# A change to a kernel

A Trainium2 kernel in raw Bass. Each change is traced through the code before it is run; then its result is given, and at the end why.

## The inputs

From the reference program:

~~~python
D_MODEL = 1024
BATCH = 1
SEQ = 256
DEPTH = 1
A_HEADS = 4
A_HEAD_DIM = 128
IDX_HEADS = 8
IDX_DIM = 64
TOPK_MAX = 256
B_HEADS = 4
B_KEY_DIM = 128
B_VAL_DIM = 128
B_CHUNK = 64
C_HEADS = 4
C_Q_RANK = 384
C_KV_RANK = 256
C_NOPE = 128
C_ROPE = 64
C_V = 128
ROPE_THETA = 10000.0
REL_BUCKETS = 32
REL_MAX_DIST = 128
D_FF = -(-8 * D_MODEL // (3 * 256)) * 256
QBLOCK = 128
EPS = 1e-6
N_BRANCH = 3
NEG_BIG = -1e30
LB_FLOOR = 1e-30
A_WIDTH = A_HEADS * A_HEAD_DIM
B_WIDTH = B_HEADS * B_VAL_DIM
C_WIDTH = C_HEADS * C_V
IN_SPLITS = (A_HEADS * A_HEAD_DIM, A_HEAD_DIM, A_HEAD_DIM,
             IDX_HEADS * IDX_DIM, IDX_DIM, IDX_HEADS,
             B_HEADS * B_KEY_DIM, B_HEADS * B_KEY_DIM,
             B_HEADS * B_VAL_DIM, B_HEADS * B_VAL_DIM,
             C_Q_RANK, C_KV_RANK, C_ROPE,
             N_BRANCH * D_MODEL)
IN_COLS = sum(IN_SPLITS)
PLE_DIM = 256
HEAD_DIM = 64
FOX_HEADS = 8
SB_HEADS = 8
FOX_WIDTH = FOX_HEADS * HEAD_DIM
D_FF_2 = 2816
def setup_inputs(seed=0):
    out = dict(first_inputs(seed))
    for name, value in second_inputs(seed + 1).items():
        if name != "x":
            out[name + "_2"] = value
    return out
def setup_inputs(seed=0):
    import zlib
    import numpy as np
    out = dict(_drawn_inputs(seed))
    spreads = {}
    factors = {'mla_q_norm': 8.0,
     'mla_kv_norm': 8.0,
     'hgrn_out_norm': 8.0,
     'attn_norm': 3.34,
     'ffn_norm': 5.05,
     'final_norm': 2.706,
     'ffn1_norm_2': 2.786,
     'forget_bias_2': 45.888,
     'q_norm_2': 8.0,
     'k_norm_2': 8.0,
     'ffn2_norm_2': 3.329,
     'ple_norm_2': 54.144}
    for name, (base, spread) in spreads.items():
        noise = np.random.default_rng([zlib.crc32(name.encode()), seed]).standard_normal(out[name].shape)
        drawn = base * np.exp(spread * noise) if base else spread * noise
        out[name] = __import__('jax').numpy.asarray(drawn.astype(out[name].dtype))
    for name, factor in factors.items():
        out[name] = (out[name] * factor).astype(out[name].dtype)
    return out
~~~

## The kernel

This version passes the check below. Parts that the changes do not touch are left out, as marked.

~~~python
from contextlib import ExitStack
import numpy as np
import concourse.bass as bass
from concourse import mybir
F32 = mybir.dt.float32
F32R = mybir.dt.float32r
I32 = mybir.dt.int32
ACT = mybir.ActivationFunctionType
ALU = mybir.AluOpType
AX = mybir.AxisListType
P = 128
T = 256
NT = T // P
D = 1024
KD = D // P
FF = 2816
KF = FF // P
A_H, B_H, C_H = 4, 4, 4
IDX_H, IDX_D = 8, 64
TOPK = 64
CHUNK = 64
# ... lines 22 to 29 left out
SLOT = 4 * FVL
HALF_SPLIT = 2
C_ID, C_ONE, C_ONE64, C_SWAP, C_CM, C_SCM, C_S01, C_TRI, C_LEV = 0, 128, 256, 384, 512, 768, 1024, 1280, 1536
LEVELS = (0, 1, 2, 4, 8, 16, 32, 64)
# ... lines 34 to 77 left out
def stream_plan():
    tiles, first = [], {}
    def add(name, n, cols, half):
        first[name] = len(tiles)
        tiles.extend((name, i, cols, half) for i in range(n))
# ... lines 83 to 109 left out
TILES, FIRST = stream_plan()
BLOCKS, ENDS = {}, {}
# ... lines 112 to 128 left out
        BLOCKS[name] = n
# ... lines 130 to 136 left out
def order_of_work():
    o, tile = [], [0]
    def tiles(n):
        for _ in range(n):
            o.append(("tile", tile[0]))
            tile[0] += 1
    def steps(*names):
        o.extend(("step", s) for s in names)
# ... lines 145 to 148 left out
    steps("norm0", "tables")
# ... lines 150 to 167 left out
    tiles(1); steps("mla_t1", "level_e7", "lev6")
    tiles(1); steps("mla_o", "level_e8", "lev7")
    tiles(1); steps("far")
# ... lines 171 to 177 stand in the diff
    steps("norm2", "norm3")
    phase("w_gu1", KF); phase("w_dn1", 16)
    steps("norm4")
# ... lines 181 to 185 left out
    tiles(1); steps("fox_t01", "fox_o0", "sb_s01")
    tiles(1); steps("fox_s10", "sb_t01", "sb_o0")
    tiles(1); steps("fox_t10", "fox_s11", "sb_s10")
# ... lines 189 to 195 stand in the diff
    steps("norm6", "split_p")
    tiles(5)
    assert tile[0] == len(TILES), tile
    return o
ORDER = order_of_work()
def area_turns(uses):
    taken = [s for kind, s in ORDER if kind == "step" and uses(s)]
    return {s: n for n, s in enumerate(taken)}
# ... lines 204 to 209 left out
TURN_A, TURN_T = area_turns(takes_a), area_turns(takes_t)
NORMS = [s for k, s in ORDER if s in [f"norm{i}" for i in range(7)]]
def build(nc, a, out_t):
    with ExitStack() as ctx:
        sems = {}
        def S(name):
            if name not in sems:
                sems[name] = ctx.enter_context(nc.semaphore(name))
            return sems[name]
# ... lines 219 to 227 left out
        hs = fixed("hs", (KD, 2 * T), F32R)
        raw = fixed("raw", (2, SLOT))
        whi = fixed("whi", (2, SLOT), F32R)
        wlo = fixed("wlo", (2, SLOT), F32R)
        tmp = fixed("tmp", (4, T))
# ... lines 233 to 236 left out
        sq = at("sq", (KD, T), hs_off)
# ... lines 238 to 240 left out
        def arena(name, off, shape, dt=F32):
            assert base + 4 * (off + int(np.prod(shape))) <= nc.sbuf_usable_end, name
            return at(name, shape, base + 4 * off, dt)
        ident = con[:, C_ID:C_ID + P]
        ones = con[:, C_ONE:C_ONE + P]
# ... lines 246 to 271 left out
        mixed1 = arena("mixed1", 12288, (KD, T))
# ... lines 273 to 305 left out
        nsq = arena("nsq", 24848, (3, T))
        nrm = arena("nrm", 25616, (T,))
        nval = arena("nval", 25872, (3, T))
# ... lines 309 to 314 stand in the diff
        sbuf = arena("sbuf", 12288, (2, T))
        hbuf = arena("hbuf", 12800, (2, T))
        dsum = arena("dsum", 13312, (2, T))
# ... lines 318 to 322 left out
        osplit2 = [arena(f"osplit2_{n}", 10240 + 2048 * i, (4, 2 * T), F32R) for i, n in enumerate(("fox", "sb"))]
        mixed2 = arena("mixed2", 14336, (KD, T))
# ... lines 325 to 349 left out
        acc = [ctx.enter_context(nc.psum_tensor(f"acc{i}", [P, 512], F32)) for i in range(4)]
        area_a = ctx.enter_context(nc.psum_tensor("area_a", [P, 4, T], F32))
        area_t = ctx.enter_context(nc.psum_tensor("area_t", [P, 4, T], F32))
# ... lines 353 to 356 left out
        def cols(h):
            return slice(64 * (h % 2), 64 * (h % 2) + 64)
# ... lines 359 to 361 left out
        def causal(tt, c0):
            return con[:, c0 + (P if tt == 0 else 0):c0 + T]
        def free_value(g):
            if g in DONE_AFTER:
                return "block_done", DONE_AFTER[g]
            return "part_done", PARTS.index(g) + 1
# ... lines 368 to 377 stand in the diff
            sp.dma_start(x[:], a["xT"].rearrange("k p t -> p k t")).then_inc(S("x_loaded"), 16)
            sp.dma_start(con[:], a["consts"]).then_inc(S("con_loaded"), 16)
            sp.dma_start(vec[:], a["vecs"]).then_inc(S("con_loaded"), 16)
            sp.dma_start(posi[:], a["pos"].partition_broadcast(P)).then_inc(S("con_loaded"), 16)
            sp.dma_start(post[:], a["pos"].rearrange("(i p) -> p i", p=P),
                         allow_slow_non_contiguous=True).then_inc(S("con_loaded"), 16)
            sp.dma_start(relb[:], a["rel_bias"].partition_broadcast(P)).then_inc(S("con_loaded"), 16)
            def load(src, slot, n, lo_needed):
                if lo_needed is not None:
                    sp.wait_ge(S("w_lo"), lo_needed)
                sp.dma_start(raw[:, slot, 0:n], src).then_inc(S(f"w_loaded{slot}"), 16)
            def load_run(name, count):
                g0 = FIRST[name]
# ... lines 391 to 395 left out
            for g, (name, i, n, _) in enumerate(TILES):
                if name[2:4] in ("gu", "dn"):
# ... lines 398 to 400 left out
                    if name == "w_gu0" and i == KF - 1:
                        sp.wait_ge(S("block_freed"), BLOCKS["gu0"] + 1)
                        sp.dma_start(fb[:], a["forget_bias"].partition_broadcast(P)).then_inc(S("fb_loaded"), 16)
                    if name == "w_gu2" and i == KF - 1:
                        sp.wait_ge(S("block_freed"), BLOCKS["gu2"] + 1)
# ... lines 406 to 413 left out
        def _(pe):
            def mm(out, w, m, start, stop):
                return nc.tensor.matmul(out, w, m, start=start, stop=stop, skip_group_check=True)
            def block_t(slot, c0, n_k, n, h, k0=0, first=True, last=True):
                bank = acc[n % 4]
                for k in range(n_k):
                    c = c0 + k * P
                    hi = (bank[:, :], whi[:, slot, c:c + P], h[:, k0 + k, :])
                    lo = (bank[:, 0:T], wlo[:, slot, c:c + P], h[:, k0 + k, 0:T])
                    begin, end = first and k == 0, last and k == n_k - 1
                    if end:
                        mm(*lo, False, False)
                        m = mm(*hi, begin, True)
                    else:
                        mm(*hi, begin, False)
                        m = mm(*lo, False, False)
                return m
            def block_n(slot, c0, pitch, width, n_k, n, h, tt, k0=0, first=True, last=True):
                out = acc[n % 4][:, 0:width]
                for k in range(n_k):
                    c = c0 + k * pitch
                    hi_t = h[:, k0 + k, P * tt:P * tt + P]
                    lo_t = h[:, k0 + k, T + P * tt:T + P * tt + P]
                    mm(out, hi_t, whi[:, slot, c:c + width], first and k == 0, False)
                    mm(out, hi_t, wlo[:, slot, c:c + width], False, False)
                    m = mm(out, lo_t, whi[:, slot, c:c + width], False, last and k == n_k - 1)
# ... lines 440 to 445 stand in the diff
            def mixer_split(name, branch):
                if (name, branch) == ("w_up1", 1):
                    pe.wait_ge(S("hgrn_split"), 1)
                else:
                    last = {"w_up1": ("dsa_o", None, "mla_o"), "w_up2": ("fox_o1", "sb_o1")}[name][branch]
                    pe.wait_ge(S("a_freed"), TURN_A[last] + 1)
            def tile(g):
                name, i, _, _ = TILES[g]
                slot = g % 2
                first_of = {"w_projT_a": (BLOCKS["kpe_ik"], 2), "w_projT_b": (BLOCKS["projT_b"], 2),
                            "w_projT_c": (BLOCKS["bq"], 2), "w_projT_d": (BLOCKS["bg"], 2),
# ... lines 457 to 463 stand in the diff
                        bank_free(n)
                        half_ready(g, b)
                        block_t(slot, b * KD * P, KD, n, hs).then_inc(S("block_done"), 1)
                elif name in ("w_up1", "w_up2"):
                    n0, src = (BLOCKS["up1"], osplit) if name == "w_up1" else (BLOCKS["up2"], osplit2)
                    if i % 2 == 0:
                        mixer_split(name, i // 2)
                    for b in range(4):
                        n = n0 + 4 * i + b
                        bank_free(n)
                        half_ready(g, b // 2)
                        block_t(slot, b * 4 * P, 4, n, src[i // 2]).then_inc(S("block_done"), 1)
                elif name == "w_avw":
                    n0 = BLOCKS["avw"]
                    bank_free(n0 + 1)
                    for half in range(2):
                        half_ready(g, half)
                        for tt in range(NT):
                            m = block_n(slot, half * 4 * AVW, AVW, AVW, 4, n0 + tt, hs, tt, 4 * half,
                                        half == 0, half == 1)
                            if half:
                                m.then_inc(S("block_done"), 1)
                elif name in ("w_bi", "w_sv"):
                    n0 = BLOCKS[name[2:]]
# ... lines 488 to 498 left out
                elif name == "w_fvl":
                    n0 = BLOCKS["fvl"]
# ... lines 501 to 513 left out
                elif name == "w_qb":
                    if i == 0:
                        pe.wait_ge(S("cq_split"), 3)
                    for b in range(3):
# ... lines 518 to 520 left out
                        block_t(slot, b * 3 * P, 3, n, cqs).then_inc(S("block_done"), 1)
                elif name == "w_kvb":
                    pe.wait_ge(S("ckv_split"), 2)
                    for b in range(4):
# ... lines 525 to 527 left out
                        block_t(slot, b * 2 * P, 2, n, ckvs).then_inc(S("block_done"), 1)
                    half_ready(g, 1)
                    for tt in range(NT):
                        n = BLOCKS["kv_c"] + 4 + tt
                        bank_free(n)
                        block_n(slot, 1024, 512, 512, 2, n, ckvs, tt).then_inc(S("block_done"), 1)
                elif name == "w_pp":
                    pe.wait_ge(S("p_split"), 2)
                    for b in range(KD):
                        n = BLOCKS["pgp"] + 8 + b
                        bank_free(n)
                        half_ready(g, b // 4)
                        block_t(slot, b * 2 * P, 2, n, ps).then_inc(S("block_done"), 1)
                else:
# ... lines 542 to 548 stand in the diff
                            pe.wait_ge(S("w_lo"), i * 4 + (2 * (g0 + j) + b + 1))
                            block_t((g0 + j) % 2, b * KD * P, KD, n0 + 2 * j + b, hs).then_inc(S("block_done"), 1)
            def down(f):
                g0, n0 = FIRST[f"w_dn{f}"], BLOCKS[f"dn{f}"]
                half = KF // 2
                pe.wait_ge(S("hid_lo"), KF * (f + 1))
                with pe.Fori(0, 2) as i:
                    for o in range(4):
                        n, g = n0 + o, g0 + 2 * o
                        pe.wait_ge(S("block_freed"), i * 4 + (n - 3))
                        for part in range(2):
                            pe.wait_ge(S("w_lo"), i * 16 + (2 * (g + part) + 1))
                            block_t((g + part) % 2, 0, 6, n, hid, half * part, part == 0, False)
                            pe.wait_ge(S("w_lo"), i * 16 + (2 * (g + part) + 2))
                            m = block_t((g + part) % 2, 6 * P, 5, n, hid, half * part + 6, False, part == 1)
                            m.then_inc(S("block_done" if part else "part_done"), 1)
            def have(*blocks):
                pe.wait_ge(S("block_freed"), max(blocks) + 1)
            def take(step):
                if step in TURN_A and TURN_A[step]:
                    pe.wait_ge(S("a_freed"), TURN_A[step])
                return area_a
            def take_t(step):
                if TURN_T[step]:
                    pe.wait_ge(S("t_freed"), TURN_T[step])
                return area_t
            flat = lambda v: v.rearrange("p a b -> p (a b)")
# ... lines 576 to 587 left out
            def transposes(step, probs, tt, tag, turn):
# ... lines 589 to 594 left out
                m.then_inc(S("t_full"), 1)
            def level(step):
                lv = int(step[3:])
                pe.wait_ge(S("level_e"), lv + 1)
                o = take(step) if step in TURN_A else take_t(step)
                for h in range(B_H):
                    for tt in range(NT):
                        at_ = slice(T * h + P * tt, T * h + P * tt + P)
                        if lv == 0:
                            w, m_ = hk[:, at_], flat(bq)[:, at_]
                        else:
                            w = m_ = he[lv % 2][:, at_]
                        m = mm(o[:, h, queries(tt)], w, m_, True, True)
# ... lines 608 to 624 stand in the diff
                    o = take(name)
                    for j in range(4):
                        h = 4 * hg + HEAD_OF_SLOT[j]
                        m = mm(o[:, j, 0:keys(tt)], iq[cols(h), h // 2, queries(tt)], ik[cols(h), 0:keys(tt)],
# ... lines 629 to 641 left out
                elif name in ("norm_cq", "norm_ckv"):
# ... lines 643 to 647 left out
                    m.then_inc(S("t_full"), 1)
# ... lines 649 to 774 left out
        def _(act):
            def fn(out, in_, f, **kw):
                return nc.scalar.activation(out, in_, f, **kw)
# ... lines 778 to 782 left out
            flat = lambda v: v.rearrange("p a b -> p (a b)")
            def split_high(g, half):
                if g >= len(TILES):
                    return
                _, _, n, mid = TILES[g]
                if half == 0:
                    act.wait_ge(S(f"w_loaded{g % 2}"), 16 * (g // 2 + 1))
                    if g >= 2:
                        s, v = free_value(g - 2)
# ... lines 792 to 801 stand in the diff
                           scale=RESIDUAL.get(n, (0, 1.0))[1]).then_inc(S("half_copied"), 1)
                split_high(g + 1, 1)
                if g == FIRST["w_pg"] + 3:
                    act.wait_ge(S("block_freed"), BLOCKS["pgp"] + 8)
# ... lines 806 to 855 stand in the diff
                    hs_high(name, "h_value", KD * HS_NORMS.index(name), lambda k: tmp[:, k % 4, :])
            def exps(tag, sc, p, tt, n):
                neg, sums, _ = softmax_columns(tag)
# ... lines 859 to 863 left out
            def turned(step, tag, tt, pt0, pt1):
                act.wait_ge(S("t_full"), TURN_T[step] + 1)
                t = flat(area_t)
# ... lines 867 to 870 left out
            def out_high(step, dst):
                act.wait_ge(S("a_full"), TURN_A[step] + 1)
                n = dst.shape[1]
                fn(dst, area_a[:, 0:n, :], ACT.Copy).then_inc(S("mix_hi"), 1)
# ... lines 875 to 880 left out
            def step(name):
# ... lines 882 to 900 left out
                elif name in ("norm_cq", "norm_ckv"):
                    q = name == "norm_cq"
                    n, src = (3, cq) if q else (2, ckv)
# ... lines 904 to 920 left out
                elif name == "decay":
# ... lines 922 to 934 left out
                    fn(hk[:], flat(bf[:, :, :]), ACT.Sigmoid, scale=-1.0).then_inc(S("key_sig"), 1)
# ... lines 936 to 940 left out
                elif name == "hgrn_n":
                    act.wait_ge(S("t_full"), TURN_T[name] + 1)
                    rms_factor(hx[1][:], flat(area_t), P, "t_freed")
                    act.wait_ge(S("block_freed"), BLOCKS["bg"] + 4)
                    fn(hx[0][:], flat(bg[:, :, :]), ACT.Silu).then_inc(S("hgrn_gate"), 1)
# ... lines 946 to 948 left out
                elif name == "hgrn_o":
                    act.wait_ge(S("a_full"), TURN_A[name] + 1)
                    fn(hx[0][:], flat(area_a), ACT.Square).then_inc(S("hgrn_squares"), 1)
                elif name == "gate_sigmoid1":
                    for b in range(3):
                        act.wait_ge(S("block_freed"), BLOCKS["gates1"] + 24)
                        v = flat(gates[:, 8 * b:8 * b + 8, :])
                        fn(v, v, ACT.Sigmoid).then_inc(S("gates_on"), 1)
                elif name == "gate_sigmoid2":
                    for b in range(2):
                        act.wait_ge(S("block_freed"), BLOCKS["gates2"] + 16)
                        v = flat(gates2[:, 8 * b:8 * b + 8, :])
                        fn(v, v, ACT.Sigmoid).then_inc(S("gates_on"), 1)
# ... lines 962 to 968 stand in the diff
                    act.wait_ge(S("block_freed"), BLOCKS["qk2"] + (4 if q else 8))
                    if not q:
                        act.wait_ge(S("fox_normed"), 1)
                    fn(n2sq[:, :, :], src, ACT.Square).then_inc(S("fox_squares"), 1)
                    act.wait_ge(S("t_full"), TURN_T[name] + 1)
                    rms_factor(flat(n2r[:, :, :]), flat(area_t), HD, "t_freed")
                elif name == "forget":
                    act.wait_ge(S("block_freed"), BLOCKS["fvl"] + 4)
                    link(fn(flog2[:], flat(flog[:, :, :]), ACT.Abs))
                    log1p_exp(flog2[:], "forget_log")
                    act.wait_ge(S("t_full"), TURN_T[name] + 1)
# ... lines 980 to 1001 left out
                    hg = int(name[-1])
                    out_high(name, osplit2[0 if name[0] == "f" else 1][:, 2 * hg:2 * hg + 2, 0:T])
# ... lines 1004 to 1010 stand in the diff
                if kind == "tile":
                    tile(what)
                elif kind == "step":
                    step(what)
# ... lines 1015 to 1019 left out
        def _(dve):
            v = nc.vector
            flat = lambda w: w.rearrange("p a b -> p (a b)")
# ... lines 1023 to 1027 left out
            def split_low(g, half):
                if g >= len(TILES):
                    return
                _, _, n, mid = TILES[g]
                dve.wait_ge(S("w_hi"), 2 * g + half + 1)
                c = slice(0, mid) if half == 0 else slice(mid, n)
                v.tensor_tensor(wlo[:, g % 2, c], raw[:, g % 2, c], whi[:, g % 2, c].bitcast(F32), ALU.subtract)\
                    .then_inc(S("w_lo"), 1)
            halves = [0]
            def read_block(n):
# ... lines 1038 to 1057 left out
                    v.tensor_tensor(SUM_DEST[n], bank, t, ALU.add).then_inc(S("block_freed"), 1)
                elif n - BLOCKS["avw"] in (0, 1):
                    tt = n - BLOCKS["avw"]
                    v.tensor_copy(av[:, tt, :], bank[:, 0:P])
                    v.tensor_copy(iw[:, tt, :], bank[:, P:AVW]).then_inc(S("block_freed"), 1)
                elif n - BLOCKS["fvl"] in (2, 3):
                    dve.wait_ge(S("fb_loaded"), 16)
                    v.tensor_tensor(flog[:, n - BLOCKS["fvl"] - 2, :], bank[:, 0:FOX_H], fb[:], ALU.add)\
                        .then_inc(S("block_freed"), 1)
                else:
                    for name, buf, first in (("bi", bi, 0), ("kv_c", vc, 4), ("fvl", fv, 0), ("sv", sv, 0)):
                        if n - BLOCKS[name] - first in (0, 1):
                            v.tensor_copy(buf[:, n - BLOCKS[name] - first, :], bank[:, :])\
                                .then_inc(S("block_freed"), 1)
# ... lines 1072 to 1074 left out
                if n >= BLOCKS["pgp"] + 8:
                    k = n - BLOCKS["pgp"] - 8
                    dve.wait_ge(S("ple_gate"), 1)
                    dve.wait_ge(S("block_freed"), n + 1)
                    link(v.tensor_tensor(pp[:, k % 2, :], pp[:, k % 2, :], pg[:, k, :], ALU.mult))
                    v.tensor_tensor(x[:, k, :], x[:, k, :], pp[:, k % 2, :], ALU.add).then_inc(S("out_ready"), 1)
            def tile(g):
                blocks = ENDING.get(g, [])
                split_low(g + 1, 0)
                for n in blocks[:len(blocks) // 2]:
                    read_block(n)
                split_low(g + 1, 1)
                for n in blocks[len(blocks) // 2:]:
                    read_block(n)
# ... lines 1089 to 1126 stand in the diff
            def norm(name):
                dve.wait_ge(S("t_freed"), TURN_T[name] + 1)
                link(v.reciprocal(xr[:], xr[:]))
                g = norm_of(name)
                for k in range(KD):
                    gain = vec[:, g + k:g + k + 1]
                    if name == "norm2":
                        v.scalar_tensor_tensor(x[:, k, :], x[:, k, :], gain, xr[:], ALU.mult, ALU.mult)\
                            .then_inc(S("x_normed"), 1)
# ... lines 1136 to 1205 left out
            def exponents(lv):
# ... lines 1207 to 1209 left out
                if lv < 8:
                    half = LEVELS[lv]
# ... lines 1212 to 1221 left out
                else:
                    b4 = hb[:].rearrange("p (h c j) -> p h c j", h=B_H, j=CHUNK)
                    e4 = e.rearrange("p (h c j) -> p h c j", h=B_H, j=CHUNK)
                    for c in range(2):
                        last = b4[:, :, c, CHUNK - 1:CHUNK].to_broadcast([P, B_H, CHUNK])
# ... lines 1227 to 1233 left out
                half = LEVELS[lv] if lv < 8 else P
# ... lines 1235 to 1239 left out
            def step(name):
# ... lines 1241 to 1260 left out
                elif name in ("norm_cq", "norm_ckv"):
                    q = name == "norm_cq"
                    n, src, out, g = (3, cq, cqs, VEC["mla_q_norm"]) if q else (2, ckv, ckvs, VEC["mla_kv_norm"])
# ... lines 1264 to 1302 left out
                elif name.startswith("lev"):
                    lv = int(name[3:])
                    in_a = name in TURN_A
                    dve.wait_ge(S("a_full" if in_a else "t_full"), (TURN_A if in_a else TURN_T)[name] + 1)
                    m = con[:, C_LEV + P * lv:C_LEV + P * (lv + 1)].bitcast(I32).unsqueeze(1)
                    out = h0[:, :, :].rearrange("p h (t n) -> p (h t) n", n=P)
                    src = (area_a if in_a else area_t)[:, :, :].rearrange("p h (t n) -> p (h t) n", n=P)
                    v.copy_predicated(out, m.to_broadcast([P, 8, P]), src)\
                        .then_inc(S("a_freed" if in_a else "t_freed"), 1)
                    dve.wait_ge(S("a_freed" if in_a else "t_freed"), (TURN_A if in_a else TURN_T)[name] + 1)
# ... lines 1313 to 1318 left out
                elif name == "hgrn_n":
                    dve.wait_ge(S("t_freed"), TURN_T[name] + 1)
                    g = VEC["hgrn_out"]
                    v.scalar_tensor_tensor(hx[2][:], flat(area_a), vec[:, g:g + 1], hx[1][:], ALU.mult, ALU.mult)\
# ... lines 1323 to 1325 left out
                    v.tensor_tensor(hx[2][:], hx[2][:], hx[0][:], ALU.mult).then_inc(S("hgrn_value"), 1)
                    dve.wait_ge(S("hgrn_hi"), 1)
                    v.tensor_tensor(osplit[1][:, :, T:2 * T], hx[2][:].rearrange("p (h n) -> p h n", h=4),
# ... lines 1329 to 1335 stand in the diff
                    src, g = (fq, VEC["q_norm"]) if q else (fk, VEC["k_norm"])
                    dve.wait_ge(S("t_freed"), TURN_T[name] + 1)
                    v.scalar_tensor_tensor(src, src, vec[:, g:g + 1], n2r[:, :, :], ALU.mult, ALU.mult)\
                        .then_inc(S("fox_normed"), 1)
                elif name == "forget":
                    dve.wait_ge(S("forget_log"), 1)
                    dve.wait_ge(S("block_freed"), BLOCKS["fvl"] + 4)
                    v.scalar_tensor_tensor(flat(flog[:, :, :]), flat(flog[:, :, :]), 0.0, flog2[:], ALU.min,
                                           ALU.subtract).then_inc(S("log_forget"), 1)
# ... lines 1345 to 1368 left out
            def tables():
# ... lines 1370 to 1383 left out
                src = ang
                for c in two_pi:
                    link(v.scalar_tensor_tensor(rest[:], turns[:], -c, src[:], ALU.mult, ALU.add))
                    src = rest
# ... lines 1388 to 1405 left out
            def decay():
# ... lines 1407 to 1423 left out
                for h in range(B_H):
                    s = slice(T * h, T * h + T)
                    base_, floor = st[:, 68 + h:69 + h], st[:, 64 + h:65 + h]
# ... lines 1427 to 1471 left out
        def _(pool):
            def gated_sums(up, gate, mixed, part, block0, blocks, branches, gates_before, mixed_before):
                for u in range(blocks):
# ... lines 1475 to 1477 left out
                    pool.wait_ge(S("block_freed"), block0 + u + 1)
                    g = gate[:, u, :]
                    if branch == 0:
                        nc.gpsimd.tensor_tensor(mixed[:, k, :], up[:, u % 4, :], g, ALU.mult)\
                            .then_inc(S("mixed"), 1)
                        continue
                    nc.gpsimd.tensor_tensor(part[:, u % 2, :], up[:, u % 4, :], g, ALU.mult)\
                        .then_inc(S("pool_step"), 1)
                    steps[0] += 1
                    pool.wait_ge(S("pool_step"), steps[0])
# ... lines 1488 to 1496 stand in the diff
    full[:, :n] = w
    return full.reshape(k // P, P, n_out, P).transpose(2, 1, 0, 3).reshape(n_out, P, (k // P) * P)
# ... lines 1499 to 1504 left out
def kernel(**inputs):
# ... lines 1506 to 1527 left out
    a["w_projT_a"] = grouped(tiled(proj, 6), 2)
# ... lines 1529 to 1542 left out
    a["w_out1"] = grouped(tiled(i["w_out"][0], 8), 2)
# ... lines 1544 to 1555 left out
    fq, fk, fv, fl, sq, sk, sv, gf, gs = np.split(w, np.cumsum(sizes)[:-1].tolist(), axis=1)
    a["w_qk2"] = grouped(tiled(cat(fq, fk, sq, sk), 16), 2)
# ... lines 1558 to 1561 left out
    a["w_out2"] = grouped(tiled(i["w_out_2"][0], 8), 2)
    a["w_pg"] = grouped(tiled(i["w_ple_gate_2"][0], 8), 2)
# ... lines 1564 to 1577 left out
~~~

## The check

Each version is built for the chip and then run in the instruction-level simulator with its race detector on. The run must end, and the outputs must be finite and agree with the reference within bounds. A version can fail by a data race, a semaphore race, a deadlock, NaN or inf, wrong values, a read of memory that it has not written, or a refusal by the build. The simulator fills memory that was never written with NaN and refuses most reads of bytes that still belong to an earlier tile.

## Change 1, to the kernel above

~~~diff
--- before.py
+++ after.py
@@ -171,7 +171,8 @@
     tiles(1); steps("hgrn_o")
     tiles(1); steps("hgrn_n")
     tiles(4); steps("gate_sigmoid1")
-    tiles(6); steps("split_mixed1")
+    tiles(5); steps("half_mixed1")
+    tiles(1); steps("split_mixed1")
     tiles(4)
     steps("norm1")
     phase("w_gu0", KF); phase("w_dn0", 16)
@@ -189,7 +190,8 @@
     tiles(1); steps("fox_t11", "fox_o1", "sb_t10")
     tiles(1); steps("sb_s11")
     tiles(2); steps("sb_t11", "sb_o1", "gate_sigmoid2")
-    tiles(4); steps("split_mixed2")
+    tiles(3); steps("half_mixed2")
+    tiles(1); steps("split_mixed2")
     tiles(4)
     steps("norm5")
     phase("w_gu2", KF); phase("w_dn2", 16)
@@ -309,6 +311,8 @@
         hx = [he[0], he[1], arena("hx2", 26896, (B_H * T,))]
         rotated = arena("rotated", 28448, (T,))
         resetc = arena("resetc", 23824, (B_H * T,))
+        sq_ring = arena("sq_ring", 19968, (2, T))
+        sq_sum = arena("sq_sum", 20480, (T,))
         hid = arena("hid", 0, (KF, 2 * T), F32R)
         gbuf = arena("gbuf", 11264, (2, T))
         ubuf = arena("ubuf", 11776, (2, T))
@@ -368,10 +372,15 @@
         def norm_of(step):
             return VEC[("attn_norm", "ffn_norm", "final_norm", "ffn1_norm", "mix_norm", "ffn2_norm",
                         "ple_norm")[NORMS.index(step)]]
-        X_READY = {"norm1": BLOCKS["out1"] + 8, "norm2": BLOCKS["dn0"] + 8, "norm4": BLOCKS["dn1"] + 8,
-                   "norm5": BLOCKS["out2"] + 8, "norm6": BLOCKS["dn2"] + 8}
+        SUMMED = {"norm1": "out1", "norm2": "dn0", "norm4": "dn1", "norm5": "out2", "norm6": "dn2"}
+        SUMMED_NORMS = list(SUMMED)
+        SQUARED = {BLOCKS[b] + k: (SUMMED_NORMS.index(n), k) for n, b in SUMMED.items() for k in range(KD)}
+        DIRECT_NORMS = ["norm0", "norm3"]
         HS_NORMS = [s for s in NORMS if s != "norm2"]
-        HS_WRITES = [s for k, s in ORDER if k == "step" and (s in HS_NORMS or s.startswith("split_mixed"))]
+        HS_WRITES = [s for k, s in ORDER if k == "step" and (s in HS_NORMS or s.endswith(("mixed1", "mixed2")))]
+        HS_STARTS = [s for s in HS_WRITES if not s.startswith("half")]
+        HS_BEFORE = {FIRST[n]: KD * i for i, n in enumerate(
+            ("w_projT_a", "w_out1", "w_gu0", "w_gu1", "w_qk2", "w_out2", "w_gu2", "w_pg"))}
         block = ctx.enter_context(nc.Block())
         @block.sync
         def _(sp):
@@ -440,6 +449,17 @@
                 return m
             def half_ready(g, half):
                 pe.wait_ge(S("w_lo"), 2 * g + half + 1)
+            def first_tile(g, n):
+                bank_free(n + 1)
+                half_ready(g, 1)
+                for k in range(KD):
+                    pe.wait_ge(S("hs_lo"), HS_BEFORE[g] + k + 1)
+                    for b in range(2):
+                        c = (b * KD + k) * P
+                        mm(acc[(n + b) % 4][:, :], whi[:, g % 2, c:c + P], hs[:, k, :], k == 0, False)
+                        m = mm(acc[(n + b) % 4][:, 0:T], wlo[:, g % 2, c:c + P], hs[:, k, 0:T], False, k == KD - 1)
+                        if k == KD - 1:
+                            m.then_inc(S("block_done"), 1)
             def bank_free(n):
                 if n >= 4:
                     pe.wait_ge(S("block_freed"), n - 3)
@@ -457,7 +477,9 @@
                             "w_gates1": (BLOCKS["gates1"], 2), "w_out1": (BLOCKS["out1"], 2),
                             "w_qk2": (BLOCKS["qk2"], 2), "w_gates2": (BLOCKS["gates2"], 2),
                             "w_out2": (BLOCKS["out2"], 2), "w_pg": (BLOCKS["pgp"], 2)}
-                if name in first_of:
+                if g in HS_BEFORE:
+                    first_tile(g, first_of[name][0])
+                elif name in first_of:
                     n0, per = first_of[name]
                     for b in range(per):
                         n = n0 + per * i + b
@@ -542,7 +564,12 @@
                     raise AssertionError(name)
             def gate_up(f):
                 g0, n0 = FIRST[f"w_gu{f}"], BLOCKS[f"gu{f}"]
-                with pe.Fori(0, KF // 2) as i:
+                first_tile(g0, n0)
+                for b in range(2):
+                    bank_free(n0 + 2 + b)
+                    half_ready(g0 + 1, b)
+                    block_t((g0 + 1) % 2, b * KD * P, KD, n0 + 2 + b, hs).then_inc(S("block_done"), 1)
+                with pe.Fori(1, KF // 2) as i:
                     for j in range(2):
                         for b in range(2):
                             pe.wait_ge(S("block_freed"), i * 4 + (n0 + 2 * j + b - 3))
@@ -608,17 +635,18 @@
                 m.then_inc(S("a_full" if step in TURN_A else "t_full"), 1)
             def step(name):
                 if name in NORMS:
-                    i = NORMS.index(name)
                     t = take_t(name)
-                    for k in range(KD):
-                        if k % 4 == 0:
-                            pe.wait_ge(S("squares"), 2 * i + k // 4 + 1)
-                        m = mm(t[:, 0, :], ones, sq[:, k, :], k == 0, k == KD - 1)
+                    if name in SUMMED:
+                        i = SUMMED_NORMS.index(name)
+                        pe.wait_ge(S("squares_added"), (KD - 2) * (i + 1))
+                        mm(t[:, 0, :], ones, sq_sum[:], True, False)
+                        pe.wait_ge(S("square"), KD * (i + 1))
+                        m = mm(t[:, 0, :], ones, sq_ring[:, (KD - 1) % 2, :], False, True)
+                    else:
+                        for k in range(KD):
+                            pe.wait_ge(S("direct_square"), KD * DIRECT_NORMS.index(name) + k + 1)
+                            m = mm(t[:, 0, :], ones, sq[:, k, :], k == 0, k == KD - 1)
                     m.then_inc(S("t_full"), 1)
-                    if name in HS_NORMS:
-                        pe.wait_ge(S("hs_lo"), KD * (HS_WRITES.index(name) + 1))
-                elif name.startswith("split_mixed"):
-                    pe.wait_ge(S("hs_lo"), KD * (HS_WRITES.index(name) + 1))
                 elif name.startswith("idx"):
                     tt, hg = int(name[3]), int(name[4])
                     have(BLOCKS["kpe_ik"] + 1, BLOCKS["iq"] + 3)
@@ -792,10 +820,20 @@
                         act.wait_ge(S(s), v)
                 c = slice(0, mid) if half == 0 else slice(mid, n)
                 fn(whi[:, g % 2, c], raw[:, g % 2, c], ACT.Copy).then_inc(S("w_hi"), 1)
+            def square(n):
+                i, k = SQUARED[n]
+                act.wait_ge(S("block_freed"), n + 1)
+                if k >= 2 or i:
+                    act.wait_ge(S("squares_added"), (KD - 2) * i + max(k - 2, 0))
+                if i and k < 2:
+                    act.wait_ge(S("t_full"), TURN_T[SUMMED_NORMS[i - 1]] + 1)
+                fn(sq_ring[:, k % 2, :], x[:, k, :], ACT.Square).then_inc(S("square"), 1)
             def tile(g):
                 split_high(g + 1, 0)
                 blocks = ENDING.get(g, [])
                 for n in blocks:
+                    if n in SQUARED and SQUARED[n][1]:
+                        square(n - 1)
                     if n in SUM_DEST or n in RESIDUAL:
                         act.wait_ge(S("block_done"), n + 1)
                         fn(tmp[:, n % 4, :], acc[n % 4][:, T:2 * T], ACT.Copy,
@@ -806,50 +844,54 @@
                     fn(flat(pg[:, :, :]), flat(pg[:, :, :]), ACT.Sigmoid).then_inc(S("ple_gate"), 1)
             def gate_up(f):
                 g0, n0 = FIRST[f"w_gu{f}"], BLOCKS[f"gu{f}"]
-                def body(t, j):
-                    g, n, u = t + g0, t * 2 + n0, t + KF * f
-                    c1, c2 = slice(0, KD * P), slice(KD * P, 2 * KD * P)
-                    if isinstance(t, int) and t == KF - 1:
-                        split_high(g + 1, 0)
-                    else:
+                def split_next(t, j, half):
+                    if isinstance(t, int):
+                        split_high(g0 + t + 1, half)
+                        return
+                    c = slice(half * KD * P, (half + 1) * KD * P)
+                    if half == 0:
                         act.wait_ge(S(f"w_loaded{1 - j}"), (t - j) * 8 + (16 * ((g0 + j + 1) // 2) + 16))
-                        act.wait_ge(S("block_done"), n)
-                        fn(whi[:, 1 - j, c1], raw[:, 1 - j, c1], ACT.Copy).then_inc(S("w_hi"), 1)
-                    for b in range(2):
-                        act.wait_ge(S("block_done"), n + (b + 1))
-                        k = (n0 + 2 * j + b) % 4
-                        fn(tmp[:, k, :], acc[k][:, T:2 * T], ACT.Copy).then_inc(S("half_copied"), 1)
-                    if isinstance(t, int) and t == KF - 1:
-                        split_high(g + 1, 1)
-                    else:
-                        fn(whi[:, 1 - j, c2], raw[:, 1 - j, c2], ACT.Copy).then_inc(S("w_hi"), 1)
-                    act.wait_ge(S("block_freed"), n + 1)
-                    fn(sbuf[:, j, :], gbuf[:, j, :], ACT.Silu).then_inc(S("silu"), 1)
-                    act.wait_ge(S("hid_value"), u + 1)
-                    fn(hid[:, t, 0:T], hbuf[:, j, :], ACT.Copy).then_inc(S("hid_hi"), 1)
+                    fn(whi[:, 1 - j, c], raw[:, 1 - j, c], ACT.Copy).then_inc(S("w_hi"), 1)
+                def copy_half(t, j, b):
+                    k = (n0 + 2 * j + b) % 4
+                    act.wait_ge(S("block_done"), t * 2 + (n0 + b + 1))
+                    fn(tmp[:, k, :], acc[k][:, T:2 * T], ACT.Copy).then_inc(S("half_copied"), 1)
+                def body(t, j, first=False, last=False):
+                    if not first:
+                        act.wait_ge(S("block_freed"), t * 2 + (n0 - 1))
+                        fn(sbuf[:, 1 - j, :], gbuf[:, 1 - j, :], ACT.Silu).then_inc(S("silu"), 1)
+                        copy_half(t - 1, 1 - j, 1)
+                    if not last:
+                        split_next(t, j, 0)
+                        split_next(t, j, 1)
+                    if not first:
+                        act.wait_ge(S("hid_value"), t + KF * f)
+                        fn(hid[:, t - 1, 0:T], hbuf[:, 1 - j, :], ACT.Copy).then_inc(S("hid_hi"), 1)
+                    if not last:
+                        copy_half(t, j, 0)
+                body(0, 0, first=True)
                 with act.Fori(0, KF // 2 - 1) as i:
-                    body(i * 2, 0)
                     body(i * 2 + 1, 1)
-                body(KF - 2, 0)
+                    body(i * 2 + 2, 0)
                 body(KF - 1, 1)
+                body(KF, 0, last=True)
             def down(f):
                 for g in range(FIRST[f"w_dn{f}"], FIRST[f"w_dn{f}"] + 16):
                     tile(g)
-            def hs_high(name, value_sem, value_base, src):
-                for k in range(KD):
+            def hs_high(name, value_sem, value_base, src, chunks=range(KD)):
+                for k in chunks:
                     act.wait_ge(S(value_sem), value_base + k + 1)
                     fn(hs[:, k, 0:T], src(k), ACT.Copy).then_inc(S("hs_hi"), 1)
             def norm(name):
-                i = NORMS.index(name)
-                if name == "norm0":
-                    act.wait_ge(S("x_loaded"), 16)
-                elif name == "norm3":
-                    act.wait_ge(S("x_normed"), KD)
+                if name in SUMMED:
+                    square(BLOCKS[SUMMED[name]] + KD - 1)
                 else:
-                    act.wait_ge(S("block_freed"), X_READY[name])
-                for k in (0, 4):
-                    fn(flat(sq[:, k:k + 4, :]), flat(x[:, k:k + 4, :]), ACT.Square).then_inc(S("squares"), 1)
-                act.wait_ge(S("eps_set"), 1)
+                    if name == "norm0":
+                        act.wait_ge(S("x_loaded"), 16)
+                    for k in range(KD):
+                        if name == "norm3":
+                            act.wait_ge(S("x_normed"), k + 1)
+                        fn(sq[:, k, :], x[:, k, :], ACT.Square).then_inc(S("direct_square"), 1)
                 act.wait_ge(S("t_full"), TURN_T[name] + 1)
                 fn(xr[:], area_t[:, 0, :], ACT.Sqrt, scale=1.0 / D, bias=epsb[:, 0:1]).then_inc(S("t_freed"), 1)
                 if name in HS_NORMS:
@@ -962,7 +1004,11 @@
                 elif name.startswith("split_mixed"):
                     base_ = 16 if name[-1] == "1" else 24 + 8
                     m = mixed1 if name[-1] == "1" else mixed2
-                    hs_high(name, "mixed", base_, lambda k: m[:, k, :])
+                    hs_high(name, "mixed", base_, lambda k: m[:, k, :], range(4, KD))
+                elif name.startswith("half_mixed"):
+                    base_ = 16 if name[-1] == "1" else 24 + 8
+                    m = mixed1 if name[-1] == "1" else mixed2
+                    hs_high(name, "mixed", base_, lambda k: m[:, k, :], range(4))
                 elif name in ("norm_fq", "norm_fk"):
                     q = name == "norm_fq"
                     src = fq if q else fk
@@ -1004,7 +1050,7 @@
                 elif name == "split_p":
                     act.wait_ge(S("p_loaded"), 16)
                     fn(ps[:, :, 0:T], praw[:, :, :], ACT.Copy).then_inc(S("p_hi"), 1)
-            act.wait_ge(S("con_loaded"), 16 * 5)
+            act.wait_ge(S("eps_set"), 1)
             split_high(0, 0)
             split_high(0, 1)
             for kind, what in ORDER:
@@ -1089,38 +1135,47 @@
             def gate_up(f):
                 g0, n0 = FIRST[f"w_gu{f}"], BLOCKS[f"gu{f}"]
                 c0 = halves[0]
-                def body(t, j):
-                    g, n, u = t + g0, t * 2 + n0, t + KF * f
-                    for b in range(2):
-                        c = slice(b * KD * P, (b + 1) * KD * P)
-                        k = (n0 + 2 * j + b) % 4
-                        if isinstance(t, int) and t == KF - 1:
-                            split_low(g + 1, b)
-                        else:
-                            dve.wait_ge(S("w_hi"), g * 2 + (b + 3))
-                            v.tensor_tensor(wlo[:, 1 - j, c], raw[:, 1 - j, c], whi[:, 1 - j, c].bitcast(F32),
-                                            ALU.subtract).then_inc(S("w_lo"), 1)
-                        dve.wait_ge(S("half_copied"), t * 2 + (c0 + b + 1))
-                        v.tensor_tensor((gbuf, ubuf)[b][:, j, :], acc[k][:, 0:T], tmp[:, k, :], ALU.add)\
-                            .then_inc(S("block_freed"), 1)
-                    dve.wait_ge(S("silu"), u + 1)
-                    dve.wait_ge(S("block_freed"), n + 2)
-                    v.tensor_tensor(hbuf[:, j, :], sbuf[:, j, :], ubuf[:, j, :], ALU.mult)\
-                        .then_inc(S("hid_value"), 1)
-                    dve.wait_ge(S("hid_hi"), u + 1)
-                    v.tensor_tensor(hid[:, t, T:2 * T], hbuf[:, j, :], hid[:, t, 0:T].bitcast(F32), ALU.subtract)\
-                        .then_inc(S("hid_lo"), 1)
+                def split_next(t, j, half):
+                    if isinstance(t, int):
+                        split_low(g0 + t + 1, half)
+                        return
+                    c = slice(half * KD * P, (half + 1) * KD * P)
+                    dve.wait_ge(S("w_hi"), t * 2 + (2 * g0 + half + 3))
+                    v.tensor_tensor(wlo[:, 1 - j, c], raw[:, 1 - j, c], whi[:, 1 - j, c].bitcast(F32),
+                                    ALU.subtract).then_inc(S("w_lo"), 1)
+                def sum_halves(t, j, b):
+                    k = (n0 + 2 * j + b) % 4
+                    dve.wait_ge(S("half_copied"), t * 2 + (c0 + b + 1))
+                    v.tensor_tensor((gbuf, ubuf)[b][:, j, :], acc[k][:, 0:T], tmp[:, k, :], ALU.add)\
+                        .then_inc(S("block_freed"), 1)
+                def body(t, j, first=False, last=False):
+                    if not first:
+                        sum_halves(t - 1, 1 - j, 1)
+                        dve.wait_ge(S("silu"), t + KF * f)
+                        dve.wait_ge(S("block_freed"), t * 2 + n0)
+                        v.tensor_tensor(hbuf[:, 1 - j, :], sbuf[:, 1 - j, :], ubuf[:, 1 - j, :], ALU.mult)\
+                            .then_inc(S("hid_value"), 1)
+                    if not last:
+                        split_next(t, j, 0)
+                        split_next(t, j, 1)
+                    if not first:
+                        dve.wait_ge(S("hid_hi"), t + KF * f)
+                        v.tensor_tensor(hid[:, t - 1, T:2 * T], hbuf[:, 1 - j, :], hid[:, t - 1, 0:T].bitcast(F32),
+                                        ALU.subtract).then_inc(S("hid_lo"), 1)
+                    if not last:
+                        sum_halves(t, j, 0)
+                body(0, 0, first=True)
                 with dve.Fori(0, KF // 2 - 1) as i:
-                    body(i * 2, 0)
                     body(i * 2 + 1, 1)
-                body(KF - 2, 0)
+                    body(i * 2 + 2, 0)
                 body(KF - 1, 1)
+                body(KF, 0, last=True)
                 halves[0] += 2 * KF
             def down(f):
                 for g in range(FIRST[f"w_dn{f}"], FIRST[f"w_dn{f}"] + 16):
                     tile(g)
             def hs_low(name, k, src):
-                base_ = KD * HS_WRITES.index(name)
+                base_ = KD * HS_STARTS.index(name.replace("half", "split"))
                 dve.wait_ge(S("hs_hi"), base_ + k + 1)
                 v.tensor_tensor(hs[:, k, T:2 * T], src, hs[:, k, 0:T].bitcast(F32), ALU.subtract)\
                     .then_inc(S("hs_lo"), 1)
@@ -1329,7 +1384,11 @@
                                     osplit[1][:, :, 0:T].bitcast(F32), ALU.subtract).then_inc(S("hgrn_split"), 1)
                 elif name.startswith("split_mixed"):
                     m = mixed1 if name[-1] == "1" else mixed2
-                    for k in range(KD):
+                    for k in range(4, KD):
+                        hs_low(name, k, m[:, k, :])
+                elif name.startswith("half_mixed"):
+                    m = mixed1 if name[-1] == "1" else mixed2
+                    for k in range(4):
                         hs_low(name, k, m[:, k, :])
                 elif name in ("norm_fq", "norm_fk"):
                     q = name == "norm_fq"
@@ -1488,9 +1547,23 @@
                     pool.wait_ge(S("mixed"), mixed_before + u - KD + 1)
                     nc.gpsimd.tensor_tensor(mixed[:, k, :], mixed[:, k, :], part[:, u % 2, :], ALU.add)\
                         .then_inc(S("mixed"), 1)
+            def sum_squares(i):
+                if i:
+                    pool.wait_ge(S("t_full"), TURN_T[SUMMED_NORMS[i - 1]] + 1)
+                for k in range(1, KD - 1):
+                    pool.wait_ge(S("square"), KD * i + k + 1)
+                    if k > 1:
+                        pool.wait_ge(S("squares_added"), (KD - 2) * i + k - 1)
+                    before = sq_ring[:, 0, :] if k == 1 else sq_sum[:]
+                    nc.gpsimd.tensor_tensor(sq_sum[:], before, sq_ring[:, k % 2, :], ALU.add)\
+                        .then_inc(S("squares_added"), 1)
             steps = [0]
             gated_sums(up1, gates, mixed1, gated1, BLOCKS["up1"], 24, 3, 0, 0)
+            for i in range(3):
+                sum_squares(i)
             gated_sums(up2, gates2, mixed2, gated2, BLOCKS["up2"], 16, 2, 3, 24)
+            for i in range(3, 5):
+                sum_squares(i)
 def tiled(w, n_out):
     k, n = w.shape
     full = np.zeros((k, n_out * P), w.dtype)
~~~

### Trace

1. Hunks in order.
 - ORDER: steps `half_mixed1` after the fifth up1 tile and `half_mixed2` after the third up2 tile.
 - Arena: `sq_ring` (2 x T floats at 19968..20479), `sq_sum` (T floats at 20480..20735).
 - Tables: `SUMMED`, `SQUARED`, `DIRECT_NORMS`, `HS_STARTS`, `HS_BEFORE` replace `X_READY`.
 - PE: `first_tile` runs two banks together, waiting on `hs_lo` chunk by chunk. It is used in `tile` and `gate_up`, whose Fori now starts at 1. The norm matmuls use `squares_added`, `square` or `direct_square`.
 - ACT: `square(n)` into the ring; `gate_up` rotated by half a tile; `hs_high` takes chunks; norms square per chunk; the opening wait is now `eps_set`.
 - DVE: `gate_up` rotated; `hs_low` base by `HS_STARTS`; mixed splits in two halves.
 - Pool: `sum_squares` before and after the up2 sums.

2. Half splits. up1 has 24 blocks, 4 per tile, so tiles i=0..4 end blocks 0..19. Blocks 16..19 are branch 2, k=0..3. The wait is `mixed` >= 16+k+1 = 17..20, reachable after tile 4. For up2, three tiles end blocks 0..11, branch 1 with k=0..3, and the base 24+8=32 gives 33..36. DVE waits `hs_hi` at 8*index+k+1, with `name.replace("half", "split")` yielding the same base for both halves. The counts agree.

3. `HS_BEFORE`: norm0, mixed1, norm1, norm3, norm4, mixed2, norm5, norm6 map to 0, 8, ..., 56, and the eight names are listed in that same order. `first_tile` waits 8i+1 to 8i+8. Middle example: w_gu1 waits 25..32, and norm3 fills hs as the fourth writer. Closed.

4. Does `first_tile` corrupt accumulation? Groups n and n+1 sit in banks n%4 and (n+1)%4. The page "PSUM" of the Trainium skill says a first matmul clears bits only in its own bank and quadrants. At k=0 the hi matmul starts over the whole bank, and the lo matmul then adds to columns 0..255. The stop falls on a half-width matmul, but the same page says the last flag changes nothing, and `skip_group_check=True` is set. Sums are complete when the last increment fires.

5. Rotated `gate_up`, first trip: body(0,0) splits tile g0+1 and copies block 0's half. Body 1 waits `block_freed` >= n0+1, runs Silu on gbuf slot 0, then copies block 1's half at `block_done` >= n0+2. DVE body 1 sums that half at `half_copied` >= c0+2, waits `silu` >= 1+22f and `block_freed` >= n0+2, and multiplies. Middle, t=10: ACT needs `block_freed` >= n0+19, meaning gate block n0+18 of t=9. Last, t=22: `block_freed` >= n0+43, gate block n0+42 of t=21, then the block n0+43 half. The loop covers t=1..20, and bodies 21 and 22 follow. Splitting into slot 1-j comes after both blocks of t-1 are done. No cycle appears.

6. Direct norms. `sq` shares bytes with hs chunks 0..3. ACT writes hs only after `t_full`, when PE has read all eight squares. norm3 squares chunk k after `x_normed` >= k+1. The counts are 1..8 and 9..16, so they match.

7. Does `eps_set` replace `con_loaded` safely? The incrementing line is left out. The old norm0 on ACT waited for `eps_set` before freeing T, and DVE's norm0 needs that, so it is set before DVE's norm0. Whether it follows the constants, or precedes DVE's first splits, is not printed. Other arena neighbours of 19968..20735 are also partly left out. Neither supports a fault.

8. The ring, writer side: `fn(sq_ring[:, k % 2, :], x[:, k, :], ACT.Square)` behind `act.wait_ge(S("squares_added"), (KD - 2) * i + max(k - 2, 0))`. Reader side, Pool at k=1: waits `square` >= 2 (i=0), reads `sq_ring[:, 0, :]` as `before` and `sq_ring[:, 1, :]`, and raises `squares_added` to 1. At k=2 it reads slot 0 and raises to 2; at k=6 to 6.

9. Is each overwrite behind its reader?
 - k=3 overwrites slot 1 (square 1), last read by the add that gives 1; the wait is 1.
 - k=4 overwrites slot 0 (square 2), read by the add that gives 2; the wait is 2.
 - k=7 overwrites slot 1 (square 5), read by the add that gives 5; the wait is 5.
 - k=2 overwrites slot 0 (square 0), which Pool reads in its first add, the one giving 1. The wait is 6i + max(0,0) = 6i: for i=0 it is 0, for i=1 it is 6, already met by the previous norm's sums. The first add is not covered.

10. Might another edge order it? Before square(2), ACT waits `block_freed` >= n+1, an increment from DVE. In the printed paths DVE's sum follows ACT's half copy and PE's block. Neither follows `squares_added`: its only waiters are ACT's `square`, Pool's own loop and PE's norm step, which comes after all eight blocks. `square` is raised by ACT itself, and Pool's wait on it orders Pool after ACT, not the reverse. The engines run independently, so Pool may still be reading slot 0 when ACT's square(2) writes it. The omitted residual lines of DVE are unchanged, and `squares_added` is new, so they cannot wait on it. The suspicion stands, once in each of the five summed norms.

11. Cross-norm reuse: for i>0 and k<2 ACT waits 6i and the previous norm's `t_full`, covering Pool's last add and PE's read of slot 1. Pool's first add waits the same `t_full` before rewriting `sq_sum`. PE waits 6(i+1) and 8(i+1). These hold.

12. Weighing: the fault met first is the unordered pair of ACT's square(2) write and Pool's first-add read of `sq_ring[:, 0, :]`, starting at the out1 blocks. It lacks an edge on every schedule, so the race detector should report it even where timing leaves the numbers right. The unseen `eps_set` and arena lines weigh less. The forecast is a data race.

Verdict before the run: it fails with a data race (chance of passing: 8 in 100).

### Result

The version failed with a data race.

~~~text
RaceCondition: Single-core race (core 0)
WRITE(sq_ring_130) without proper synchronization with prior op READ(sq_ring_130) which is Pool instruction #46, but this WRITE is only synchronized with Pool instructions through #45.
Prior Instruction I-9193 :  PL TensorTensor wait:S[square]>=2 out=[dt.float32@sq_sum_131_set:[[256, 128], [1, 256]]] in=[dt.float32@sq_ring_130_set:[[512, 128], [1, 256]], dt.float32@sq_ring_130_set+256:[[512, 128], [1, 256]]] op=AluOpType.add  update:S[squares_added]++1
Current Instruction I-5545 : ACT Activation wait:S[squares_added]>=0 out=[dt.float32@sq_ring_130_set:[[512, 128], [1, 256]]] in=[dt.float32@x_49_set+512:[[2048, 128], [1, 256]], 0, 1, 0] func=ActivationFunctionType.Square  update:S[square]++1
~~~

## Trying a fix

Step 9 found this. The write, ACT I-5545, reads `x_49_set+512`, so k=2, and waits `squares_added` >= 0; the unordered read, Pool I-9193 waiting `square` >= 2, is the k=1 add. The k=2 wait has to count that add: 6i+1 in every summed norm.

~~~diff
--- before.py
+++ after.py
@@ -825,5 +825,5 @@
                 act.wait_ge(S("block_freed"), n + 1)
                 if k >= 2 or i:
-                    act.wait_ge(S("squares_added"), (KD - 2) * i + max(k - 2, 0))
+                    act.wait_ge(S("squares_added"), (KD - 2) * i + max(k - 2, int(k > 1)))
                 if i and k < 2:
                     act.wait_ge(S("t_full"), TURN_T[SUMMED_NORMS[i - 1]] + 1)
~~~

The added counts become 0, 0, 1, 1, 2, 3, 4, 5 for k=0..7, so each overwrite follows the add that read its slot. The first add needs only squares 0 and 1, which ACT issues before square 2, so no cycle arises. Pool reaches each norm's sums after gated sums that do not need them. The main risk is a second fault hidden so far, in left-out arena neighbours or the `eps_set` order. Chance of passing: 82 in 100.

The patched version passed the check.

The pass confirms that the k=2 wait closes the reported race; the patched version was not run on a chip. The patch cures the fault and gives up the unsafe overlap of square 2 with Pool's first add.

"each overwrite follows the add" leaves out that for k=1 with i > 0 PE was the last to read that slot; `t_full` orders that read. "needs only squares 0 and 1" omits that add's `t_full` wait for i > 0.

## Why change 1 failed

The deciding rule comes from the code's counts: an add that reads two ring slots and raises one count releases both slots with that count, so the next write to either slot has to be ordered after it.

Before the change, `sq` held all eight chunks of a norm. No slot was reused within a norm, and Pool did not read them.

The Trainium skill's architecture page says engines run in parallel and synchronise only through semaphores, so a chip could sum the wrong square (not run).

The trace in hindsight. The forecast before the run was right, and steps 9 and 10 decided it; both hold.

Step 7 rested on left-out lines for `eps_set` and the arena neighbours. Step 10 drew on unprinted residual lines of DVE, which the diff leaves alone, and the race message bears it out. Steps 1 and 2 assumed which up1 and up2 tiles precede the half splits, since part of ORDER is left out. The patched version keeps all these lines, so its pass settles those doubts for the check, not for the chip. Its pass also fits step 11's finding that reuse between norms holds.

To carry over. When a change adds a small ring between engines, list for each overwrite the reader's increment that releases that slot. Do this one by one where the first reader consumes two slots with one increment, as the general offset can be one short there.
